# Hybrid sequence block: SSD scan, gated recurrence, memory attention, output projection

A Trainium2 kernel in Tile, and a series of changes to it. Each change is traced through the code, then its result is given.

The kernel works on 16 blocks of 256 tokens in three phases: phase_a does a state-space scan, phase_b a gated recurrence in chunks of 64, and phase_c attends over a memory and applies the output projection. Phase_a stores the normalised, transposed input of each block in the DRAM tiles hTd, and the two branch outputs go through ysT and yrT to phase_c. TensorE does the projections as three F32R products of high and low halves, ScalarE and VectorE empty PSUM and do the elementwise work, GpSimd masks and powers, and the sync queue moves the data. Within each phase, weave interleaves generators for neighbouring blocks, which fixes the code order of their instructions. Tile derives waits from that order and from the slots of each tag.

## The inputs

The reference program's inputs, by name, type and shape:

~~~text
x: float32 [1, 4096, 1024]
mem: float32 [1, 256, 1024]
mem_norm_w: float32 [1024]
w_mem_kv: float32 [1024, 512]
pre_norm_w: float32 [1, 1024]
w_in: float32 [1, 1024, 3208]
conv_w: float32 [1, 4, 1024]
conv_b: float32 [1, 1024]
dt_bias: float32 [1, 8]
a_log: float32 [1, 8]
d_skip: float32 [1, 8]
ssm_norm_w: float32 [1, 512]
shift_mu: float32 [1, 1152]
w0: float32 [1, 256]
w2: float32 [1, 64, 256]
a0: float32 [1, 256]
a2: float32 [1, 64, 256]
k_k: float32 [1, 256]
k_a: float32 [1, 256]
r_k: float32 [1, 4, 64]
lnx_w: float32 [1, 256]
lnx_b: float32 [1, 256]
w_out: float32 [1, 1024, 1024]
post_norm_w: float32 [1, 1024]
~~~

## The kernel

This version passes the check below. Parts that the changes do not touch are left out, as marked.

~~~python
from contextlib import ExitStack
import concourse.bass as bass
import concourse.tile as tile
from concourse import mybir
from concourse._compat import with_exitstack
F32 = mybir.dt.float32
F32R = mybir.dt.float32r
BF16 = mybir.dt.bfloat16
AF = mybir.ActivationFunctionType
ALU = mybir.AluOpType
AX = mybir.AxisListType
P = 128
D = 1024
KB = D // P
NT = 256
NPT = NT // P
WCG = 260
C_DT = 1536
C_RW = 1544
C_XQ = C_RW + 1152
C_XG = C_XQ + 256
EXPM05 = 0.6065306597126334
# ... lines 23 to 29 left out
):
    nc = tc.nc
    phases = dbg["phases"] if dbg else "ABC"
    S = x.shape[1]
    NS = S // NT
    x2, out2, w2d, wo2d = x[0], out[0], w_in[0], w_out[0]
    v, s, g, te, sy = nc.vector, nc.scalar, nc.gpsimd, nc.tensor, nc.sync
    const = ctx.enter_context(tc.tile_pool(name="const", bufs=1))
    hp = ctx.enter_context(tc.tile_pool(name="hp", bufs=2))
    ps = ctx.enter_context(tc.tile_pool(name="ps", bufs=1, space=bass.MemoryType.PSUM))
    dram = ctx.enter_context(tc.tile_pool(name="dram", bufs=1, space=bass.MemoryType.DRAM))
    def psum(tag, bufs):
        return ps.tile([P, 512], F32, name="ps_" + tag, tag=tag, bufs=bufs)
    ps_tr = lambda: psum("tr", 2)
    ps_pj = lambda: psum("pj", 2)
    ones = const.tile([P, P], F32, name="ones")
    v.memset(ones, 1.0)
    ident = const.tile([P, P], F32, name="ident")
    g.affine_select(out=ident, in_=ones, pattern=[[1, P]], compare_op=ALU.is_equal,
                    fill=0.0, base=0, channel_multiplier=-1)
    triu = const.tile([P, P], F32, name="triu")
    g.affine_select(out=triu, in_=ones, pattern=[[1, P]], compare_op=ALU.is_ge,
                    fill=0.0, base=0, channel_multiplier=-1)
    mhalf = const.tile([P, 32], F32, name="mhalf")
    v.memset(mhalf, -0.5)
    NPR = 79
    prow = const.tile([P, P], F32, name="prow")
    r0 = 0
    prm = {}
    def param(name, ap):
        nonlocal r0
        n = ap.shape[0]
        sy.dma_start(out=prow[r0:r0 + n, :], in_=ap)
        prm[name] = (r0, n)
        r0 += n
# ... lines 65 to 76 left out
    pcol = const.tile([P, nrow], F32, name="pcol")
    s.copy(out=pcol, in_=pps[:, 0:nrow])
    col = lambda name: pcol[:, prm[name][0]:prm[name][0] + prm[name][1]]
    cwh = const.tile([P, 40], F32, name="cwh")
    v.tensor_scalar(out=cwh, in0=pcol[:, prm["cw"][0]:prm["cw"][0] + 40], scalar1=0.5, scalar2=None, op0=ALU.mult)
    wst_pool = ctx.enter_context(tc.tile_pool(name="wst", bufs=2))
    wc_pool = ctx.enter_context(tc.tile_pool(name="wc", bufs=4))
    def load_w(src, parts, outs, scale):
        tot = sum(p[1] for p in parts)
        for kq in range(4):
            st = wst_pool.tile([P, 2, WCG], F32, name="w_st", tag="wst")
# ... lines 88 to 104 left out
    def wtile(pool, n, tag):
        return (pool.tile([P, KB, n], F32R, name="w_hi", tag=tag + "h"),
                pool.tile([P, KB, n], F32R, name="w_lo", tag=tag + "l"))
    def load_cm(src, c0, pools, scale):
        ws = [wtile(p_, P, "wc") for p_ in pools]
        load_w(src, [(c0, P * len(ws))], [(w_[0], w_[1], n_ * P, P) for n_, w_ in enumerate(ws)], scale)
        return ws
    def load_tm(src, parts, pool, tag, scale):
        n_ = sum(p_[1] for p_ in parts)
        w_ = wtile(pool, n_, tag)
        load_w(src, parts, [(w_[0], w_[1], 0, n_)], scale)
        return w_
    def weave(*streams):
        live = [[gen, n_, 0] for gen, n_ in streams]
        while live:
            cur = min(live, key=lambda e: (e[2] + 0.5) / e[1])
            try:
                next(cur[0])
                cur[2] += 1
            except StopIteration:
                live.remove(cur)
    def new_hT():
        return (hp.tile([P, KB, NT], F32R, name="hh", tag="hh"), hp.tile([P, KB, NT], F32R, name="hl", tag="hl"))
    def load_hT(i, hT):
        for n_ in range(2):
            sy.dma_start(out=hT[n_].bitcast(F32), in_=hTd[i][:, n_])
        yield
    def row_rstd(src, junk, rs, n_):
        s.activation(out=junk, in_=src, func=AF.Square, accum_out=rs)
        g.tensor_scalar(out=rs, in0=rs, scalar1=1.0 / n_, scalar2=1e-6, op0=ALU.mult, op1=ALU.add)
        g.tensor_tensor(out=rs, in0=rs, in1=mhalf[:, 0:1], op=ALU.pow)
    def split_T(src, hT, t):
        for half in range(2):
            pt = ps_tr()
            for q in range(4):
                k = half * 4 + q
                te.transpose(pt[:, q * P:(q + 1) * P], src[:, k * P:(k + 1) * P], ident)
            ks, tsl = slice(half * 4, half * 4 + 4), slice(t * P, (t + 1) * P)
            ptv = pt.rearrange("p (k c) -> p k c", c=P)
            s.copy(out=hT[0][:, ks, tsl], in_=ptv)
            v.tensor_tensor(out=hT[1][:, ks, tsl], in0=ptv, in1=hT[0][:, ks, tsl].bitcast(F32), op=ALU.subtract)
            yield
    def proj_cm(w, hT, outp, step=24):
        n = 0
        for k in range(KB):
            for (a, b) in ((w[0], hT[0]), (w[0], hT[1]), (w[1], hT[0])):
                te.matmul(outp, lhsT=a[:, k, :], rhs=b[:, k, :], start=(n == 0), stop=(n == 3 * KB - 1))
                n += 1
                if n % step == 0:
                    yield
    def proj_tm(w, hT, t, ncol, outp, step=24):
        tsl = slice(t * P, (t + 1) * P)
        n = 0
        for k in range(KB):
            for (a, b) in ((hT[0], w[0]), (hT[0], w[1]), (hT[1], w[0])):
                te.matmul(outp, lhsT=a[:, k, tsl], rhs=b[:, k, 0:ncol], start=(n == 0), stop=(n == 3 * KB - 1))
                n += 1
                if n % step == 0:
                    yield
    def drain(gen):
        for _ in gen:
            pass
    hTd = [dram.tile([P, 2, KB, NT], F32, name=f"hTd{i}") for i in range(NS)]
    ysT = [dram.tile([P, 4, NT], F32, name=f"ysT{i}") for i in range(NS)]
    yrT = [dram.tile([P, 2, NT], F32, name=f"yrT{i}") for i in range(NS)]
    def phase_a():
        actx = ctx_a
        ac = actx.enter_context(tc.tile_pool(name="ac", bufs=1))
        aw = actx.enter_context(tc.tile_pool(name="aw", bufs=1))
        H = 8
        bc8 = ac.tile([P, 3, 8], F32, name="bc8")
        for n_, ap in enumerate((dt_bias, a_log, d_skip)):
            sy.dma_start(out=bc8[:, n_, :], in_=ap[0].partition_broadcast(P))
        negA = ac.tile([P, 8], F32, name="negA")
        s.activation(out=negA, in_=bc8[:, 1, :], func=AF.Exp)
        v.tensor_scalar(out=negA, in0=negA, scalar1=-1.0, scalar2=None, op0=ALU.mult)
        nw = ac.tile([P, 512], F32, name="nw")
        sy.dma_start(out=nw, in_=ssm_norm_w[0].partition_broadcast(P))
        v.tensor_scalar(out=nw, in0=nw, scalar1=0.5, scalar2=None, op0=ALU.mult)
        wcA = actx.enter_context(tc.tile_pool(name="wcA", bufs=4))
        wzA = actx.enter_context(tc.tile_pool(name="wzA", bufs=2))
        wz = [load_tm(w2d, [(1024 + 256 * n_, 256), (C_DT + 4 * n_, 4)], wzA, "wz", col("prew")) for n_ in range(2)]
        wA = []
        for gq in range(4):
            wA += load_cm(w2d, gq * 256, [wc_pool if gq < 2 else wcA] * 2, col("prew"))
        halo = ac.tile([P, 8, 3], F32, name="halo")
        v.memset(halo, 0.0)
        st0 = aw.tile([P, 512], F32, name="prev", tag="prev", bufs=2)
        v.memset(st0, 0.0)
        state = {"prev": st0}
        def build_hT(i, hT):
            for t in range(NPT):
                j = i * NPT + t
                xt = aw.tile([P, D], F32, name="xt", tag="xt", bufs=2)
                sy.dma_start(out=xt, in_=x2[j * P:(j + 1) * P, :])
                junk = aw.tile([P, D], BF16, name="junk", tag="junk")
                rs = aw.tile([P, 1], F32, name="rs", tag="rs", bufs=2)
                row_rstd(xt, junk, rs, D)
                v.tensor_scalar(out=xt, in0=xt, scalar1=rs, scalar2=None, op0=ALU.mult)
                yield from split_T(xt, hT, t)
            for n_ in range(2):
                sy.dma_start(out=hTd[i][:, n_], in_=hT[n_].bitcast(F32))
        def stage1(i, hT, r):
            r["zs"] = []
            dtr = aw.tile([P, NPT, 8], F32, name="dtr", tag="dtr", bufs=2)
            for t in range(NPT):
                zst = aw.tile([P, 512], F32, name="zs", tag="zs", bufs=3)
                for gz in range(2):
                    pz = ps_pj()
                    yield from proj_tm(wz[gz], hT, t, 260, pz[:, 0:260])
                    tz = aw.tile([P, 256], F32, name="tz", tag="tz", bufs=2)
# ... lines 216 to 223 left out
            for gq in (2, 3, 0, 1):
# ... lines 225 to 229 left out
                ux = aw.tile([P, 2, NT + 3], F32, name=f"ux{gq}", tag=f"ux{gq}")
                s.copy(out=ux[:, :, 3:], in_=pj.rearrange("p (b t) -> p b t", b=2))
                hs = halo[:, gq * 2:gq * 2 + 2, :]
                g.tensor_copy(out=ux[:, :, 0:3], in_=hs)
                g.tensor_copy(out=hs, in_=ux[:, :, NT:NT + 3])
                cc = aw.tile([P, 2, NT], F32, name=f"cc{gq}", tag=f"cc{gq}", bufs=1 if gq < 2 else 2)
                for b_ in range(2):
                    bb = gq * 2 + b_
                    wj = lambda j: cwh[:, j * 8 + bb:j * 8 + bb + 1]
                    s.activation(out=cc[:, b_, :], in_=pj[:, b_ * NT:(b_ + 1) * NT], func=AF.Identity,
                                 scale=wj(3), bias=cwh[:, 32 + bb:33 + bb])
                    for j in range(3):
                        v.scalar_tensor_tensor(out=cc[:, b_, :], in0=ux[:, b_, j:j + NT], scalar=wj(j),
                                               in1=cc[:, b_, :], op0=ALU.mult, op1=ALU.add)
                th = aw.tile([P, 2, NT], F32, name="th", tag="th")
                s.activation(out=th, in_=cc, func=AF.Tanh)
                v.scalar_tensor_tensor(out=cc, in0=th, scalar=1.0, in1=cc, op0=ALU.add, op1=ALU.mult)
                r["xbc"].append(cc)
            drain(dtg)
        def dt_path(i, dtr, r):
            T16 = lambda nm, b=1: aw.tile([P, NPT, 8], F32, name=nm, tag=nm, bufs=b)
# ... lines 251 to 271 left out
            acs = T16("acs", 2)
            s.copy(out=acs.rearrange("p a b -> p (a b)"), in_=pa[:, 0:16])
            ea = T16("ea", 2)
            s.activation(out=ea, in_=acs, func=AF.Exp)
# ... lines 276 to 278 left out
            acT = aw.tile([16, P], F32, name="acT", tag="acT", bufs=2)
            s.copy(out=acT, in_=pat[0:16, 0:P])
            rowd = dram.tile([16, P], F32, name=f"rowd{i}")
            sy.dma_start(out=rowd, in_=acT)
            Rs = []
            for c in range(NPT):
                R = aw.tile([P, 8, P], F32, name="R", tag="R", bufs=2)
# ... lines 286 to 288 left out
            r.update(dt=dt, acs=acs, R=Rs, ea=ea)
        h3 = lambda t_: t_.rearrange("p (h d) -> p h d", d=64)
        b3 = lambda t_: t_.unsqueeze(2).broadcast_to([P, 8, 64])
        def stage2(i, r):
            q = [{} for _ in range(NPT)]
            def decay(c):
                R, acs = r["R"][c], r["acs"][:, c, :]
                last = R[:, :, P - 1:P].rearrange("p h o -> p (h o)")
                cd = aw.tile([P, 8], F32, name="cd", tag="cd", bufs=2)
                s.activation(out=cd, in_=last, func=AF.Exp)
                de = aw.tile([P, 8], F32, name="de", tag="de", bufs=2)
                v.tensor_tensor(out=de, in0=last, in1=acs, op=ALU.subtract)
                s.activation(out=de, in_=de, func=AF.Exp)
                v.tensor_tensor(out=R, in0=R, in1=acs.unsqueeze(2).broadcast_to([P, 8, P]), op=ALU.subtract)
                g.affine_select(out=R, in_=R, pattern=[[0, 8], [1, P]], compare_op=ALU.is_ge, fill=-1e30,
                                base=0, channel_multiplier=-1)
                s.activation(out=R, in_=R, func=AF.Exp)
                q[c].update(cd=cd, de=de)
            def tmaj(c):
# ... lines 308 to 315 left out
                xst = aw.tile([P, 512], F32, name="xst", tag="xst", bufs=2)
                s.copy(out=xst, in_=px)
                btm = aw.tile([P, 256], F32, name="btm", tag="btm", bufs=2)
                s.copy(out=btm, in_=pb[:, 0:256])
                xdt = aw.tile([P, 512], F32, name="xdt", tag="xdt")
                v.tensor_tensor(out=h3(xdt), in0=h3(xst), in1=b3(r["dt"][:, c, :]), op=ALU.mult)
                xde = aw.tile([P, 512], F32, name="xde", tag="xde")
# ... lines 323 to 325 left out
            def gram(c):
                cs = slice(c * P, (c + 1) * P)
                bt, ct, R = r["xbc"][0], r["xbc"][1], r["R"][c]
                pg = psum("g", 1)
                for gr in range(2):
                    te.matmul(pg[:, gr * P:(gr + 1) * P], lhsT=bt[:, gr, cs], rhs=ct[:, gr, cs], start=True, stop=True)
                for gr in range(2):
                    v.tensor_tensor(out=R[:, gr * 4:gr * 4 + 4, :], in0=R[:, gr * 4:gr * 4 + 4, :],
                                    in1=pg[:, gr * P:(gr + 1) * P].unsqueeze(1).broadcast_to([P, 4, P]), op=ALU.mult)
            def yoff(c):
# ... lines 336 to 341 left out
                nprev = aw.tile([P, 512], F32, name="prev", tag="prev", bufs=2)
                g.tensor_tensor(out=h3(nprev), in0=h3(prev), in1=b3(q[c]["cd"]), op=ALU.mult)
                y = aw.tile([P, 512], F32, name="y", tag="y")
# ... lines 345 to 348 left out
            def states(c):
                pst, nprev = psum("st", 1), state["prev"]
                for gr in range(2):
                    te.matmul(pst[:, gr * 256:gr * 256 + 256], lhsT=q[c]["btm"][:, gr * P:(gr + 1) * P],
                              rhs=q[c]["xde"][:, gr * 256:gr * 256 + 256], start=True, stop=True)
                v.tensor_tensor(out=nprev, in0=nprev, in1=pst, op=ALU.add)
            def ydiag(c):
# ... lines 356 to 362 left out
                sq = aw.tile([P, 2], F32, name="sq", tag="sq", bufs=2)
# ... lines 364 to 372 left out
            def yout(c):
                y = q[c]["y"]
                py = ps_tr()
                for b_ in range(4):
                    te.transpose(py[:, b_ * P:(b_ + 1) * P], y[:, b_ * P:(b_ + 1) * P], ident)
                yT = aw.tile([P, 4, P], F32, name="yT", tag="yT", bufs=2)
                s.copy(out=yT.rearrange("p b t -> p (b t)"), in_=py)
                sy.dma_start(out=ysT[i][:, :, c * P:(c + 1) * P], in_=yT)
            decay(0)
# ... lines 382 to 403 left out
            yout(1)
        hT = new_hT()
        drain(build_hT(0, hT))
        prev_r = None
        for i in range(NS + 1):
# ... lines 409 to 412 left out
            if i < NS:
                streams.append((stage1(i, hT, r), 12))
                if i + 1 < NS:
                    hT = new_hT()
                    streams.append((build_hT(i + 1, hT), 4))
            weave(*streams)
            prev_r = r
    def phase_b():
        bc = ctx_b.enter_context(tc.tile_pool(name="bc", bufs=1))
        wcB = ctx_b.enter_context(tc.tile_pool(name="wcB", bufs=5))
        bw = ctx_b.enter_context(tc.tile_pool(name="bw", bufs=1))
        C = 64
        NC_ = NT // C
        NPC = 2 * NC_
        wB = load_cm(w2d, C_RW, [wc_pool] * 2, col("prew"))
        wB += load_cm(w2d, C_RW + 256, [wc_pool] * 2, col("prew"))
        wB += load_cm(w2d, C_RW + 1024, [wcB], col("prew"))
        wB += load_cm(w2d, C_RW + 512, [wcB] * 2, col("prew"))
        wB += load_cm(w2d, C_RW + 768, [wcB] * 2, col("prew"))
        wr, wk, wlat, wv, wg = wB[0:2], wB[2:4], wB[4], wB[5:7], wB[7:9]
        wl = bc.tile([P, 256], F32, name="wl")
        sy.dma_start(out=wl[0:64, :], in_=w2[0])
        sy.dma_start(out=wl[64:128, :], in_=a2[0])
        hsel = bc.tile([P, 2], F32, name="hsel")
        for h in range(2):
            v.tensor_reduce(out=hsel[:, h:h + 1], in_=ident[:, h * 64:h * 64 + 64], axis=AX.X, op=ALU.add)
        hones = bc.tile([P, P], F32, name="hones")
        for h in range(2):
            v.tensor_scalar(out=hones[:, h * 64:h * 64 + 64], in0=ones[:, 0:64], scalar1=hsel[:, h:h + 1], scalar2=0.5,
                            op0=ALU.mult, op1=ALU.mult)
        lm = bc.tile([P, 2], F32, name="lm")
# ... lines 444 to 446 left out
        hm = bc.tile([P, 1], F32, name="hm")
        v.tensor_reduce(out=hm, in_=ident.rearrange("p (a b) -> p a b", b=64)[:, :, 0:32], axis=AX.XY, op=ALU.add)
        amask = bc.tile([P, P], F32, name="amask")
        mk = bw.tile([P, 256], F32, name="mk", tag="tmp")
# ... lines 451 to 457 left out
        smask = bc.tile([P, NC_, C + 1], F32, name="smask")
        v.memset(smask, 1.0)
        v.memset(smask[:, :, 0:1], 0.0)
        lw = bc.tile([P, 2, NC_, C + 1], F32, name="lw")
        v.memset(lw, 0.0)
        i16 = bc.tile([P, 16, 16], F32, name="i16")
        g.affine_select(out=i16, in_=ones[:, 0:16].unsqueeze(1).broadcast_to([P, 16, 16]), pattern=[[1, 16], [-1, 16]],
                        compare_op=ALU.is_equal, fill=0.0, base=0, channel_multiplier=0)
        nct = bc.tile([P, 16, 32], F32, name="nct")
        v.memset(nct, 0.0)
        pw = bc.tile([P, NPC, 32], F32, name="pw")
        v.memset(pw, 0.0)
        mu = col("mu")
        omu = bc.tile([P, 9], F32, name="omu")
        v.tensor_scalar(out=omu, in0=mu, scalar1=-1.0, scalar2=1.0, op0=ALU.mult, op1=ALU.add)
        cm = bc.tile([P, 9], F32, name="cm")
        v.memset(cm, 0.0)
        def scaled(nm, src, m_, a_):
            t_ = bc.tile([P, 2], F32, name=nm)
            v.tensor_scalar(out=t_, in0=col(src), scalar1=m_, scalar2=a_, op0=ALU.mult, op1=ALU.add)
            return t_
        w0h, a0h = scaled("w0h", "w0", 0.5, 0.0), scaled("a0h", "a0", 0.5, 0.0)
        kah, kai = scaled("kah", "ka", 0.5, 0.0), scaled("kai", "ka", -0.5, 1.0)
        lwh, lbh = scaled("lwh", "lw", 0.5, 0.0), scaled("lbh", "lb", 0.5, 0.0)
        st0 = bw.tile([P, 2, C], F32, name="ST", tag="ST", bufs=4)
        v.memset(st0, 0.0)
        state = {"ST": st0}
        B2 = lambda nm, b=1: bw.tile([P, 2, NT], F32, name=nm, tag=nm, bufs=b)
        ch = lambda t_: t_.rearrange("p b (c t) -> p b c t", t=C)
        def shifted(hT, ws, m0, nm, b=1):
            nb = len(ws)
# ... lines 489 to 492 left out
            us = bw.tile([P, nb, NT], F32, name=nm, tag=nm, bufs=b)
            tt = bw.tile([P, 2, NT], F32, name="tt", tag="tt", bufs=2)
# ... lines 495 to 499 left out
            v.tensor_tensor(out=cm[:, m0:m0 + nb], in0=pv[:, :, NT - 1], in1=mu[:, m0:m0 + nb], op=ALU.mult)
            return us
        def stage1(i, hT, res):
            lat = yield from shifted(hT, [wlat], 8, "lat")
# ... lines 504 to 506 left out
            for b_ in range(2):
                te.matmul(pw_[:, b_ * NT:(b_ + 1) * NT], lhsT=wl[0:64, b_ * P:(b_ + 1) * P], rhs=lat[0:64, 0, :],
                          start=True, stop=True)
            thw = B2("thw")
# ... lines 511 to 514 left out
            for b_ in range(2):
                te.matmul(pa_[:, b_ * NT:(b_ + 1) * NT], lhsT=wl[64:128, b_ * P:(b_ + 1) * P], rhs=lat[64:128, 0, :],
                          start=True, stop=True)
            tha = B2("tha")
# ... lines 519 to 523 left out
            E1 = bw.tile([P, 2, NC_, C + 1], F32, name="E1", tag="E1", bufs=2)
# ... lines 525 to 538 left out
            rho = bw.tile([P, 8], F32, name="rho", tag="rho")
            v.tensor_scalar(out=rho, in0=pss[:, 0:8], scalar1=1e-24, scalar2=None, op0=ALU.max)
            g.tensor_tensor(out=rho, in0=rho, in1=mhalf[:, 0:8], op=ALU.pow)
            rhx = bw.tile([P, 4, 2, C], F32, name="t512", tag="t512", bufs=2)
# ... lines 543 to 558 left out
            AR = bw.tile([P, 2, NC_, 2, C], F32, name="AR", tag="AR", bufs=2)
            BK = bw.tile([P, 2, NC_, 2, C], F32, name="BK", tag="BK")
# ... lines 561 to 580 left out
            tg = bw.tile([P, 2, NT], F32, name="tt", tag="tt", bufs=2)
            s.activation(out=tg, in_=gg, func=AF.Tanh, scale=0.5)
            v.scalar_tensor_tensor(out=gg, in0=tg, scalar=1.0, in1=gg, op0=ALU.add, op1=ALU.mult)
            res.update(AR=AR, BK=BK, E1=E1, v=vv, bv=bv, sg=gg)
        def stage2(i, r):
            AR, BK, E1 = r["AR"], r["BK"], r["E1"]
            AT = bw.tile([P, NPC, 2, P], F32, name="AT", tag="AT")
            UV = bw.tile([P, NPC, 2, C], F32, name="UV", tag="UV")
            for p_ in range(2):
                for h in range(2):
                    hs = slice(h * 64, h * 64 + 64)
                    pa = psum("g", 1) if h == 0 else ps_tr()
                    for c_ in range(NC_):
                        te.matmul(pa[:, c_ * P:(c_ + 1) * P], lhsT=BK[hs, p_, c_].rearrange("p a t -> p (a t)"),
# ... lines 595 to 600 left out
            for q in range(4):
                qs = slice(q * 32, q * 32 + 32)
                h, half = q // 2, q % 2
                (s.copy if half else v.tensor_copy)(
                    out=nct[qs, :, 0:2 * NPC].rearrange("p t (c b) -> p c b t", b=2),
                    in_=AT[qs, :, h, half * 32:half * 32 + 32].rearrange("p c (b t) -> p c b t", b=2))
            nt = bw.tile([P, NPC, C], F32, name="nt", tag="nt")
            for h in range(2):
                hs = slice(h * 64, h * 64 + 64)
                s.copy(out=nt[hs], in_=AT[hs, :, h, 0:C])
            pv = ps_tr()
            for p_ in range(2):
# ... lines 613 to 619 left out
            for h in range(2):
                os_ = slice((1 - h) * 64, (1 - h) * 64 + 64)
                s.copy(out=UV[os_, :, h, :], in_=pv[os_].rearrange("p (c t) -> p c t", t=C))
            yield
            nl = bw.tile([P, 16, 32], F32, name="t512", tag="t512", bufs=2)
            v.transpose(out=nl.rearrange("p a b -> p (a b)"), in_=nct.rearrange("p a b -> p (a b)"))
            N = bw.tile([P, 16, 16], F32, name="N", tag="N")
            T = bw.tile([P, 16, 16], F32, name="T", tag="T")
            tmp = bw.tile([P, 256], F32, name="tmp", tag="tmp")
# ... lines 629 to 631 left out
            for j in range(1, 15):
                n_ = 15 - j
                tv = tmp[:, 0:n_ * j].rearrange("p (a b) -> p a b", b=j)
                v.tensor_tensor(out=tv, in0=N[:, j + 1:16, j:j + 1].broadcast_to([P, n_, j]),
                                in1=T[:, j:j + 1, 0:j].broadcast_to([P, n_, j]), op=ALU.mult)
                v.tensor_tensor(out=T[:, j + 1:16, 0:j], in0=T[:, j + 1:16, 0:j], in1=tv, op=ALU.add)
            BKt = bw.tile([P, NPC, P], F32, name="BKt", tag="BKt")
            for p_ in range(2):
                pt = ps_tr()
                for c_ in range(NC_):
                    te.transpose(pt[:, c_ * P:(c_ + 1) * P], BK[:, p_, c_].rearrange("p a t -> p (a t)"), ident)
                s.copy(out=BKt[:, p_ * NC_:(p_ + 1) * NC_, :].rearrange("p c j -> p (c j)"), in_=pt)
                yield
            for h in range(2):
# ... lines 646 to 649 left out
            te_ = bw.tile([P, 16, 32], F32, name="t512", tag="t512", bufs=2)
            for tb in range(2):
                v.tensor_scalar(out=te_[:, :, tb * 16:tb * 16 + 16], in0=T, scalar1=lm[:, tb:tb + 1], scalar2=None, op0=ALU.mult)
            dt_ = bw.tile([P, 16, 32], F32, name="t512", tag="t512", bufs=2)
            v.transpose(out=dt_.rearrange("p a b -> p (a b)"), in_=te_.rearrange("p a b -> p (a b)"))
            TT = bw.tile([P, NPC, 2, 32], F32, name="TT", tag="TT")
            Df = bw.tile([P, NPC, 32], F32, name="Df", tag="Df", bufs=2)
            Dt = bw.tile([P, NPC, 32], F32, name="Dt", tag="Dt")
            s.copy(out=Dt.rearrange("p c (b t) -> p c b t", b=2), in_=dt_[:, :, 0:2 * NPC].rearrange("p t (c b) -> p c b t", b=2))
            v.transpose(out=Df.rearrange("p c t -> p (c t)"), in_=Dt.rearrange("p c t -> p (c t)"))
            pp = psum("g", 1)
# ... lines 661 to 666 left out
            yield
            s.copy(out=pw[:, :, 0:16], in_=pp[:, 0:NPC * 16].rearrange("p (c t) -> p c t", t=16))
            po = psum("g", 1)
            for pc in range(NPC):
# ... lines 671 to 676 left out
            Df = bw.tile([P, NPC, 32], F32, name="Df", tag="Df", bufs=2)
# ... lines 678 to 685 left out
            p2 = bw.tile([P, NPC, 32], F32, name="p2", tag="Df", bufs=2)
            for h in range(2):
                b_ = slice(h * 64 + 32, h * 64 + 64)
                s.copy(out=p2[b_], in_=pp[b_, 0:NPC * 32].rearrange("p (c t) -> p c t", t=32))
            po = psum("g", 1)
            for pc in range(NPC):
# ... lines 692 to 694 left out
            for h in range(2):
                a_, b_ = slice(h * 64, h * 64 + 32), slice(h * 64 + 32, h * 64 + 64)
                s.copy(out=TT[b_, :, 1, :], in_=Dt[b_])
            yield
            for h in range(2):
                a_ = slice(h * 64, h * 64 + 32)
                (s.copy if h else v.tensor_copy)(out=TT[a_, :, 1, :], in_=po[a_, 0:NPC * 32].rearrange("p (c t) -> p c t", t=32))
            r.update(AT=AT, UV=UV, BKt=BKt, TT=TT)
        def stage3(i, r):
# ... lines 704 to 706 left out
            for c_ in range(NC_):
                ST = state["ST"]
                pcs = (c_, NC_ + c_)
                yield
                for h in range(2):
                    hs = slice(h * 64, h * 64 + 64)
                    (s.copy if h else v.tensor_copy)(out=UV[hs, c_::NC_, h, :], in_=ST[hs])
                S0 = bw.tile([P, 2, C], F32, name="S0", tag="S0")
                g.tensor_tensor(out=S0, in0=ST, in1=E1[:, :, c_, C:C + 1].broadcast_to([P, 2, C]), op=ALU.mult)
# ... lines 716 to 721 left out
                X = bw.tile([P, 2, C], F32, name="X", tag="X")
# ... lines 723 to 729 left out
                for h in range(2):
                    hs = slice(h * 64, h * 64 + 64)
                    (s.copy if h else v.tensor_copy)(out=UV[hs, c_::NC_, h, :],
                                                     in_=pch[hs, 128:256].rearrange("p (b t) -> p b t", b=2))
                for p_, pc in enumerate(pcs):
# ... lines 735 to 738 left out
                STn = bw.tile([P, 2, C], F32, name="ST", tag="ST", bufs=4)
# ... lines 740 to 742 left out
                if c_ % 2 == 1:
                    for p_ in range(2):
                        for h in range(2):
                            hs = slice(h * 64, h * 64 + 64)
                            for step in range(2):
                                for par in range(2):
# ... lines 749 to 752 left out
                                    if step == 0:
                                        te.matmul(yo, lhsT=AR[hs, p_, cq, 1, :], rhs=sts[cq][hs, p_, :], start=True, stop=False)
                                    else:
                                        te.matmul(yo, lhsT=AT[:, pc, h, C:2 * C], rhs=UV[:, pc, h, :], start=False, stop=True)
            r["py"] = pys
        def stage4(i, r):
            pys = r["py"]
            mean = bw.tile([P, 2, 4], F32, name="mean", tag="mean")
# ... lines 761 to 763 left out
            yc = bw.tile([P, NPC, C], F32, name="yc", tag="yc")
            for h in range(2):
                v.tensor_tensor(out=yc[:, h::2, :], in0=pys[h][:, 0:256].rearrange("p (c t) -> p c t", t=C),
                                in1=mean[:, h, :].unsqueeze(2).broadcast_to([P, 4, C]), op=ALU.subtract)
            yq = bw.tile([P, NPC, C], F32, name="yq", tag="t512", bufs=2)
            s.activation(out=yq, in_=yc, func=AF.Square)
            var = bw.tile([P, NPC], F32, name="var", tag="var")
# ... lines 771 to 786 left out
            g.tensor_tensor(out=yT, in0=yT, in1=r["bv"], op=ALU.add)
            v.tensor_tensor(out=yT, in0=yT, in1=r["sg"], op=ALU.mult)
            sy.dma_start(out=yrT[i], in_=yT)
        def stage23(i, r):
            yield from stage2(i, r)
            yield from stage3(i, r)
        hT = new_hT()
        drain(load_hT(0, hT))
        prev_r, prev2_r = None, None
        for i in range(NS + 2):
# ... lines 797 to 799 left out
            if prev_r is not None:
                streams.append((stage23(i - 1, prev_r), 26))
            r = {} if i < NS else None
            if i < NS:
                streams.append((stage1(i, hT, r), 28))
                if i + 1 < NS:
                    hT = new_hT()
                    streams.append((load_hT(i + 1, hT), 4))
            weave(*streams)
            prev_r, prev2_r = r, prev_r
    def phase_c():
        cc = ctx_c.enter_context(tc.tile_pool(name="cc", bufs=1))
        wo_pool = ctx_c.enter_context(tc.tile_pool(name="wo", bufs=4))
        cw = ctx_c.enter_context(tc.tile_pool(name="cw", bufs=1))
        H = 4
        pnw = cc.tile([P, D], F32, name="pnw")
        sy.dma_start(out=pnw, in_=post_norm_w[0].partition_broadcast(P))
        wq = load_cm(w2d, C_XQ, [wc_pool] * 2, col("prew"))
        wxg = load_cm(w2d, C_XG, [wc_pool] * 2, col("prew"))
        wkv = [load_tm(w_mem_kv, [(256 * n_, 256)], wo_pool, "wo", col("memw")) for n_ in range(2)]
        mT = new_hT()
        for t in range(2):
            mt = cw.tile([P, D], F32, name="xr", tag="xr", bufs=3)
            sy.dma_start(out=mt, in_=mem[0][t * P:(t + 1) * P, :])
            mj = cw.tile([P, D], F32, name="xr", tag="xr", bufs=3)
            ms = cw.tile([P, 1], F32, name="ms", tag="ms")
            row_rstd(mt, mj, ms, D)
            v.tensor_scalar(out=mj, in0=mt, scalar1=ms, scalar2=None, op0=ALU.mult)
            drain(split_T(mj, mT, t))
        kh = cc.tile([P, 2, NT], F32R, name="kh")
        kl = cc.tile([P, 2, NT], F32R, name="kl")
# ... lines 831 to 835 left out
        s.activation(out=kh, in_=pkv, func=AF.Copy, scale=0.125)
        v.scalar_tensor_tensor(out=kl, in0=pkv, scalar=0.125, in1=kh.bitcast(F32), op0=ALU.mult, op1=ALU.subtract)
        vm = cc.tile([P, 2, 256], F32, name="vm")
        for t in range(2):
            pv = ps_pj()
            drain(proj_tm(wkv[1], mT, t, 256, pv[:, 0:256]))
            s.activation(out=vm[:, t, :], in_=pv[:, 0:256], func=AF.Copy, scale=0.5)
        wo = [load_tm(wo2d, [(256 * n_, 256)], wo_pool, "wo", None) for n_ in range(4)]
        def attn(i, hT, Y):
            YH, YL = Y
            qh = cw.tile([P, 2, NT], F32R, name="qh", tag="qh")
            ql = cw.tile([P, 2, NT], F32R, name="ql", tag="ql")
# ... lines 848 to 850 left out
            pqv = pq.rearrange("p (b t) -> p b t", b=2)
            s.copy(out=qh, in_=pqv)
            v.tensor_tensor(out=ql, in0=pqv, in1=qh.bitcast(F32), op=ALU.subtract)
            pg = ps_pj()
            for b_ in range(2):
                yield from proj_cm(wxg[b_], hT, pg[:, b_ * NT:(b_ + 1) * NT])
            pgv = pg.rearrange("p (b t) -> p b t", b=2)
            sg = cw.tile([P, 2, NT], F32, name="sg", tag="sg")
            s.activation(out=sg, in_=pgv, func=AF.Tanh, scale=0.5)
            v.scalar_tensor_tensor(out=sg, in0=sg, scalar=1.0, in1=pgv, op0=ALU.add, op1=ALU.mult)
            for n_ in range(3):
                yl = cw.tile([P, 2, NT], F32, name="yl", tag="yl")
                sy.dma_start(out=yl, in_=ysT[i][:, n_ * 2:n_ * 2 + 2, :] if n_ < 2 else yrT[i])
                bs = slice(n_ * 2, n_ * 2 + 2)
                s.copy(out=YH[:, bs, :], in_=yl)
                v.tensor_tensor(out=YL[:, bs, :], in0=yl, in1=YH[:, bs, :].bitcast(F32), op=ALU.subtract)
            for t in range(NPT):
                ts_ = slice(t * P, (t + 1) * P)
                po = ps_pj()
                for g_ in range(2):
                    pr = cw.tile([P, 2, 256], F32, name="pr", tag="pr", bufs=2)
                    mx = cw.tile([P, 2], F32, name="mx", tag="mx", bufs=2)
                    sm = cw.tile([P, 2], F32, name="sm", tag="sm", bufs=2)
                    psc = psum(("g", "yo")[g_], 1)
                    hs = slice(g_ * 64, g_ * 64 + 64)
                    for p_ in range(2):
                        o = psc[:, p_ * 256:p_ * 256 + 256]
                        te.matmul(o, lhsT=qh[hs, p_, ts_], rhs=kh[hs, p_, :], start=True, stop=False)
                        te.matmul(o, lhsT=qh[hs, p_, ts_], rhs=kl[hs, p_, :], start=False, stop=False)
                        te.matmul(o, lhsT=ql[hs, p_, ts_], rhs=kh[hs, p_, :], start=False, stop=True)
                    yield
                    v.tensor_reduce(out=mx, in_=psc.rearrange("p (h m) -> p h m", h=2), axis=AX.X, op=ALU.max)
# ... lines 883 to 890 left out
                    pT = cw.tile([P, 2, 2, P], F32, name="pT", tag="pT")
                    pt = ps_tr()
                    for h in range(2):
                        for m_ in range(2):
                            o = (h * 2 + m_) * P
                            te.transpose(pt[:, o:o + P], pr[:, h, m_ * P:(m_ + 1) * P], ident)
                    s.copy(out=pT.rearrange("p h m t -> p (h m t)"), in_=pt)
                    yield
                    for p_ in range(2):
                        for m_ in range(2):
                            n_ = p_ * 2 + g_
                            te.matmul(po[g_ * 64:g_ * 64 + 64, p_ * P:(p_ + 1) * P], lhsT=vm[:, m_, n_ * 64:n_ * 64 + 64],
                                      rhs=pT[:, p_, m_, :], start=(m_ == 0), stop=(m_ == 1))
                ya = sg[:, :, ts_]
                v.tensor_tensor(out=ya, in0=po[:, 0:256].rearrange("p (b t) -> p b t", b=2), in1=sg[:, :, ts_], op=ALU.mult)
                s.copy(out=YH[:, 6:8, ts_], in_=ya)
                v.tensor_tensor(out=YL[:, 6:8, ts_], in0=ya, in1=YH[:, 6:8, ts_].bitcast(F32), op=ALU.subtract)
        def outp(i, Y):
            for t in range(NPT):
                j = i * NPT + t
                xr = cw.tile([P, D], F32, name="xr", tag="xr", bufs=3)
                sy.dma_start(out=xr, in_=x2[j * P:(j + 1) * P, :])
                pos = [psum("yd", 1), psum("st", 1)]
                for n_ in range(4):
                    yield from proj_tm(wo[n_], Y, t, 256, pos[n_ // 2][:, (n_ % 2) * 256:(n_ % 2) * 256 + 256], 12)
                sq = cw.tile([P, 2], F32, name="sq", tag="sq2", bufs=2)
                ots = []
                for n_ in range(2):
                    ot = cw.tile([P, 512], F32, name="ot", tag="ot", bufs=2)
                    s.activation(out=ot, in_=pos[n_], func=AF.Square, accum_out=sq[:, n_:n_ + 1])
                    ots.append(ot)
                g.tensor_tensor(out=sq[:, 0:1], in0=sq[:, 0:1], in1=sq[:, 1:2], op=ALU.add)
                g.tensor_scalar(out=sq[:, 0:1], in0=sq[:, 0:1], scalar1=1.0 / D, scalar2=1e-6, op0=ALU.mult, op1=ALU.add)
                g.tensor_tensor(out=sq[:, 0:1], in0=sq[:, 0:1], in1=mhalf[:, 0:1], op=ALU.pow)
                for n_ in range(2):
                    cs = slice(n_ * 512, n_ * 512 + 512)
                    v.scalar_tensor_tensor(out=ots[n_], in0=pos[n_], scalar=sq[:, 0:1], in1=pnw[:, cs], op0=ALU.mult, op1=ALU.mult)
                    g.tensor_tensor(out=xr[:, cs], in0=ots[n_], in1=xr[:, cs], op=ALU.add)
                sy.dma_start(out=out2[j * P:(j + 1) * P, :], in_=xr)
        new_Y = lambda: (cw.tile([P, KB, NT], F32R, name="yh", tag="yh", bufs=2), cw.tile([P, KB, NT], F32R, name="ylo", tag="ylo", bufs=2))
        hT = new_hT()
        drain(load_hT(0, hT))
        prev_Y = None
        for i in range(NS + 1):
            streams = []
            Y = None
            if i < NS:
                Y = new_Y()
                streams.append((attn(i, hT, Y), 16))
            if prev_Y is not None:
                streams.append((outp(i - 1, prev_Y), 16))
            if i + 1 < NS:
                hT = new_hT()
                streams.append((load_hT(i + 1, hT), 4))
            weave(*streams)
            prev_Y = Y
    if "A" in phases:
        with ExitStack() as ctx_a:
            phase_a()
    if "B" in phases:
        with ExitStack() as ctx_b:
            phase_b()
    if "C" in phases:
        with ExitStack() as ctx_c:
            phase_c()
    if dbg and ("ysT" in dbg or "yrT" in dbg):
        with tc.tile_pool(name="dbg", bufs=2) as dp:
            for i in range(NS):
                for src, dst in ((ysT, dbg.get("ysT")), (yrT, dbg.get("yrT"))):
                    if dst is None: continue
                    nb_ = src[i].shape[1]; t_ = dp.tile([P, nb_, NT], F32, name="dbgt")
                    sy.dma_start(out=t_, in_=src[i])
                    sy.dma_start(out=dst[:, :, i * NT:(i + 1) * NT].rearrange("b p t -> p b t"), in_=t_)
_INS = ["x", "mem", "mem_norm_w", "w_mem_kv", "pre_norm_w", "w_in", "conv_w", "conv_b", "dt_bias", "a_log",
        "d_skip", "ssm_norm_w", "shift_mu", "w0", "w2", "a0", "a2", "k_k", "k_a", "r_k", "lnx_w", "lnx_b",
        "w_out", "post_norm_w"]
_OUTS = [((1, 4096, 1024), "float32")]
def kernel(**inputs):
# ... lines 969 to 975 left out
    for name in _INS:
        a = _np.ascontiguousarray(inputs[name])
        arrays[f"in_{name}_dram"] = a
        args.append(nc.dram_tensor(f"in_{name}_dram", a.shape, _mybir.dt.from_np(a.dtype), kind="ExternalInput").ap())
    for i, (shape, dtype) in enumerate(_OUTS):
        dt = _mybir.dt.from_np(_np.dtype(dtype))
        args.append(nc.dram_tensor(f"out_{i}_dram", shape, dt, kind="ExternalOutput").ap())
    with _tile.TileContext(nc) as tc:
        tile_hymba_trunk(tc, *args)
    r = _run(nc, [arrays], core_ids=[0])
    return r.results[0]["out_0_dram"]
~~~

## The check

Each version is built for the chip and then run in the instruction-level simulator with its race detector on. The run must end, and the outputs must be finite and agree with the reference within bounds. A version can fail by a data race (a PSUM bank conflict among them), a semaphore race, a deadlock, NaN or inf, wrong values, a read of memory that it has not written, or a refusal by the build. The simulator fills memory that was never written with NaN and refuses most reads of bytes that still belong to an earlier tile. Tile gives a tile its slot at its first write; tiles of one tag take their slots in the order in which the code first writes them, while other ready work may be reordered; a deadlock over slots is found when the kernel is built.

## Change 1, to the kernel above

~~~diff
--- before.py
+++ after.py
@@ -817,6 +817,7 @@
         wq = load_cm(w2d, C_XQ, [wc_pool] * 2, col("prew"))
         wxg = load_cm(w2d, C_XG, [wc_pool] * 2, col("prew"))
         wkv = [load_tm(w_mem_kv, [(256 * n_, 256)], wo_pool, "wo", col("memw")) for n_ in range(2)]
+        hx = (cw.tile([P, KB, NT], F32R, name="hx0"), cw.tile([P, KB, NT], F32R, name="hx1"))
         mT = new_hT()
         for t in range(2):
             mt = cw.tile([P, D], F32, name="xr", tag="xr", bufs=3)
@@ -859,7 +860,7 @@
             s.activation(out=sg, in_=pgv, func=AF.Tanh, scale=0.5)
             v.scalar_tensor_tensor(out=sg, in0=sg, scalar=1.0, in1=pgv, op0=ALU.add, op1=ALU.mult)
             for n_ in range(3):
-                yl = cw.tile([P, 2, NT], F32, name="yl", tag="yl")
+                yl = cw.tile([P, 2, NT], F32, name="yl", tag="yl", bufs=2)
                 sy.dma_start(out=yl, in_=ysT[i][:, n_ * 2:n_ * 2 + 2, :] if n_ < 2 else yrT[i])
                 bs = slice(n_ * 2, n_ * 2 + 2)
                 s.copy(out=YH[:, bs, :], in_=yl)
@@ -901,7 +902,7 @@
                             n_ = p_ * 2 + g_
                             te.matmul(po[g_ * 64:g_ * 64 + 64, p_ * P:(p_ + 1) * P], lhsT=vm[:, m_, n_ * 64:n_ * 64 + 64],
                                       rhs=pT[:, p_, m_, :], start=(m_ == 0), stop=(m_ == 1))
-                ya = sg[:, :, ts_]
+                ya = cw.tile([P, 2, P], F32, name="ya", tag="ya")
                 v.tensor_tensor(out=ya, in0=po[:, 0:256].rearrange("p (b t) -> p b t", b=2), in1=sg[:, :, ts_], op=ALU.mult)
                 s.copy(out=YH[:, 6:8, ts_], in_=ya)
                 v.tensor_tensor(out=YL[:, 6:8, ts_], in0=ya, in1=YH[:, 6:8, ts_].bitcast(F32), op=ALU.subtract)
@@ -927,15 +928,18 @@
                     v.scalar_tensor_tensor(out=ots[n_], in0=pos[n_], scalar=sq[:, 0:1], in1=pnw[:, cs], op0=ALU.mult, op1=ALU.mult)
                     g.tensor_tensor(out=xr[:, cs], in0=ots[n_], in1=xr[:, cs], op=ALU.add)
                 sy.dma_start(out=out2[j * P:(j + 1) * P, :], in_=xr)
-        new_Y = lambda: (cw.tile([P, KB, NT], F32R, name="yh", tag="yh", bufs=2), cw.tile([P, KB, NT], F32R, name="ylo", tag="ylo", bufs=2))
-        hT = new_hT()
+        nrot = [1]
+        def rot():
+            nrot[0] += 1
+            return hx if nrot[0] % 3 == 0 else new_hT()
+        hT = rot()
         drain(load_hT(0, hT))
         prev_Y = None
         for i in range(NS + 1):
             streams = []
             Y = None
             if i < NS:
-                Y = new_Y()
+                Y = rot()
                 streams.append((attn(i, hT, Y), 16))
             if prev_Y is not None:
                 streams.append((outp(i - 1, prev_Y), 16))
~~~

Phase_c's Y pairs now come from rot(), which returns the fixed pair hx or a new_hT() pair, while yl gets two buffers and ya its own tile. Two things are to be checked: whether the two hh and hl slots can serve hT and Y in first-write order without a circular wait, and whether outp has finished reading a Y in hx before attn rewrites it.

`nrot` starts at 1, so rot() gives hx on its second call and every third call after it: the Y of blocks 0, 3, 6, 9, 12 and 15. The other Y pairs share the two hh and hl slots with hT. Block 2 shows the tightest case: Y1 and hT 2 hold the slots. weave runs load_hT(3) after two attn steps, before YH's first write, so hT 3 comes first, then Y2. hT 2 is freed by attn(2)'s projections, which need neither new tile. Y1 is freed by outp(1), which needs only "yd", "st", xr, sq2 and ot, none of them held by attn. Both slots come free, and both waiters are served.

hx is one pair of tiles, so code order decides. outp(0) reads Y0 inside the weave of i = 1 and ends there; attn(3) writes hx in the weave of i = 3, and Tile makes those writes wait for the matmul reads. The prefetch uses new_hT() and never touches hx. The old Y tiles took 32 KiB per partition; hx, the second yl and ya take 19.

Verdict: it passes the check.

Result: the version passed the check.

## Change 2, to the kernel above

~~~diff
--- before.py
+++ after.py
@@ -430,9 +430,12 @@
         wB += load_cm(w2d, C_RW + 512, [wcB] * 2, col("prew"))
         wB += load_cm(w2d, C_RW + 768, [wcB] * 2, col("prew"))
         wr, wk, wlat, wv, wg = wB[0:2], wB[2:4], wB[4], wB[5:7], wB[7:9]
-        wl = bc.tile([P, 256], F32, name="wl")
+        wl = bw.tile([P, 256], F32, name="wl", tag="tmp")
         sy.dma_start(out=wl[0:64, :], in_=w2[0])
         sy.dma_start(out=wl[64:128, :], in_=a2[0])
+        wlh, wll = bc.tile([P, 256], F32R, name="wlh"), bc.tile([P, 256], F32R, name="wll")
+        s.copy(out=wlh, in_=wl)
+        v.tensor_tensor(out=wll, in0=wl, in1=wlh.bitcast(F32), op=ALU.subtract)
         hsel = bc.tile([P, 2], F32, name="hsel")
         for h in range(2):
             v.tensor_reduce(out=hsel[:, h:h + 1], in_=ident[:, h * 64:h * 64 + 64], axis=AX.X, op=ALU.add)
~~~

The tile wl moves from pool bc to pool bw under tag "tmp", and its values are also split into two new F32R tiles, wlh and wll. Two things are to be checked: whether wlh and wll are formed after both DMAs into wl have landed, and whether wl's last read can complete before mk needs the single "tmp" slot.

Two DMAs write wl[0:64] and wl[64:128]. `s.copy(out=wlh, in_=wl)` reads all 128 partitions, and the subtraction reads wl and wlh, so Tile makes both wait for both DMAs. The split is formed correctly. The matmuls of stage1 are not changed, though: they still take `lhsT=wl[0:64, ...]` and `lhsT=wl[64:128, ...]`.

bw has bufs=1, so tag "tmp" has one slot. wl takes it at its DMAs and keeps it until its last read, in stage1(15). mk is the next tile of the tag, and its first write stands in the set-up, before any stage1.

Reordering cannot reach stage1(15) first. stage2(0) writes `tmp` under the same tag, behind mk; without it the loop over T stops, and te_, dt_, Dt and the part of TT copied from Dt are never made. te_ also precedes the rhx of stage1(2) in the first-write order of tag "t512", so stage1(2) cannot write rhx. E1 has two slots, the first freed by stage3(0), which follows stage2(0). Thus mk waits for wl, wl for stage1(15), stage1 for stage2(0), and stage2(0)'s tmp for mk.

Verdict: it deadlocks.

Result: the version deadlocked.

~~~text
DeadlockException: Deadlock detected!
Tile mk_10627 (needed by I-10629, InstTensorScalarAffineSelect from kernel.py::458) is waiting for a slot of tag 'tmp' of pool 'bw' (bufs=1); all of that tag's slots are held by wl_10608.
Tile w_hi_21972 (needed by I-21978, InstActivation from kernel.py::99) is waiting for a slot of tag 'wch' of pool 'wc' (bufs=4); all of that tag's slots are held by w_hi_10406, w_hi_10408, w_hi_10450, w_hi_10452.
Tile w_st_21996 (needed by I-21997, InstDMACopy from kernel.py::90) is waiting for a slot of tag 'wst' of pool 'wst' (bufs=2); all of that tag's slots are held by w_st_21976, w_st_21986.
Tile ps_g_11036 (needed by I-11037, InstMatmult from kernel.py::597) is waiting for a slot of tag 'g' of pool 'ps' (bufs=1); all of that tag's slots are held by ps_g_11007.
[cut]
~~~

## Change 3, on top of change 1

~~~diff
--- before.py
+++ after.py
@@ -860,7 +860,7 @@
             s.activation(out=sg, in_=pgv, func=AF.Tanh, scale=0.5)
             v.scalar_tensor_tensor(out=sg, in0=sg, scalar=1.0, in1=pgv, op0=ALU.add, op1=ALU.mult)
             for n_ in range(3):
-                yl = cw.tile([P, 2, NT], F32, name="yl", tag="yl", bufs=2)
+                yl = cw.tile([P, 2, NT], F32, name="yl", tag="yl")
                 sy.dma_start(out=yl, in_=ysT[i][:, n_ * 2:n_ * 2 + 2, :] if n_ < 2 else yrT[i])
                 bs = slice(n_ * 2, n_ * 2 + 2)
                 s.copy(out=YH[:, bs, :], in_=yl)
@@ -902,7 +902,7 @@
                             n_ = p_ * 2 + g_
                             te.matmul(po[g_ * 64:g_ * 64 + 64, p_ * P:(p_ + 1) * P], lhsT=vm[:, m_, n_ * 64:n_ * 64 + 64],
                                       rhs=pT[:, p_, m_, :], start=(m_ == 0), stop=(m_ == 1))
-                ya = cw.tile([P, 2, P], F32, name="ya", tag="ya")
+                ya = sg[:, :, ts_]
                 v.tensor_tensor(out=ya, in0=po[:, 0:256].rearrange("p (b t) -> p b t", b=2), in1=sg[:, :, ts_], op=ALU.mult)
                 s.copy(out=YH[:, 6:8, ts_], in_=ya)
                 v.tensor_tensor(out=YL[:, 6:8, ts_], in0=ya, in1=YH[:, 6:8, ts_].bitcast(F32), op=ALU.subtract)
@@ -944,7 +944,7 @@
             if prev_Y is not None:
                 streams.append((outp(i - 1, prev_Y), 16))
             if i + 1 < NS:
-                hT = new_hT()
+                hT = rot()
                 streams.append((load_hT(i + 1, hT), 4))
             weave(*streams)
             prev_Y = Y
~~~

The hT prefetch in phase_c's loop now draws from rot(), yl returns to one buffer, and ya becomes a slice of sg. Two things are to be checked: whether each DMA into yl waits for the previous tile's reads into YH and YL, and whether load_hT(i + 1) writes hx only after the code's last outp(i - 1) read of a Y held there.

yl again has the one slot of cw's bufs=1. Each attn writes three yl tiles in turn, each by one DMA, and each is read by `s.copy(out=YH[:, bs, :], in_=yl)` and by the subtraction into YL. The tile's release depends on both reads, and the next DMA needs the slot, so it waits for both. Nothing between them needs a second yl. This place holds, with less overlap than in the version it starts from.

For hx, number the values of `nrot`: 2 for the first hT, then 3 and 4 at i = 0, 5 and 6 at i = 1. Multiples of three give hx: Y0 has 3, and hT 2 has 6. At i = 1 weave therefore interleaves outp(0), reading Y0, with load_hT(2), writing the same pair. load's key is 0.5/4; outp's reaches 2.5/16 after two steps, so the DMAs come after only `wo[0]` of t = 0. The code puts wo[1] to wo[3] of t = 0 and all of t = 1 behind the DMAs, and Tile orders them so. They multiply block 2's hT, without a race, and the rows of block 0 are wrong.

Verdict: it gives wrong values.

Result: the version gave wrong values.

~~~text
output 0 (1, 4096, 1024): relative error 6.738e-01 (under 2e-2 is asked for); farthest at (0, 210, 214): -15.16912841796875 for 15.415096282958984
~~~
